# A change to a kernel

A Trainium2 kernel in Tile for eight cores. Each change is traced through the code before it is run; then its result is given, and at the end why.

## The inputs

From the reference program:

~~~python
D_MODEL = 1024
BATCH = 1
SEQ = 512
DEPTH = 2
HEAD_DIM = 64
ROPE_THETA = 10000.0
LN_EPS = 1e-5
A_HEADS = 8
MOBA_BLOCK = 256
MOBA_TOPK = 3
MOBA_Q_CHUNK = 32
B_HEADS = 8
B_KV_HEADS = 2
SWA_WINDOW = 128
C_HEADS = 8
C_NOPE_DIM = 64
C_ROPE_DIM = 32
C_V_DIM = 64
C_KV_LATENT = 128
IDX_HEADS = 8
IDX_DIM = 32
DSA_TOPK = 256
DSA_Q_CHUNK = 128
D_HEADS = 8
SB_Q_BLOCK = 128
MIX_WIDTH = A_HEADS * HEAD_DIM + B_HEADS * HEAD_DIM
EVEN_SIZES = (A_HEADS * HEAD_DIM, A_HEADS * HEAD_DIM, A_HEADS * HEAD_DIM,
              B_HEADS * HEAD_DIM, B_KV_HEADS * HEAD_DIM, B_KV_HEADS * HEAD_DIM, MIX_WIDTH)
ODD_SIZES = (C_HEADS * C_NOPE_DIM, C_HEADS * C_ROPE_DIM, C_KV_LATENT, C_ROPE_DIM,
             IDX_HEADS * IDX_DIM, IDX_DIM, IDX_HEADS,
             D_HEADS * HEAD_DIM, D_HEADS * HEAD_DIM, D_HEADS * HEAD_DIM, MIX_WIDTH)
EVEN_IN = sum(EVEN_SIZES)
ODD_IN = sum(ODD_SIZES)
DEEPNORM_ALPHA = (2 * DEPTH) ** 0.25
DEEPNORM_BETA = (8 * DEPTH) ** -0.25
def setup_float32(seed: int = 0) -> dict:
    key = jax.random.key(0)
    ks = jax.random.split(key, 13)
    n_even = (DEPTH + 1) // 2
    n_odd = DEPTH // 2
    def nrm(k, shape, s):
        return jax.random.normal(k, shape, jnp.float32) * s
    return {
        'x': nrm(ks[0], (BATCH, SEQ, D_MODEL), 1.0),
        'c': nrm(ks[1], (BATCH, D_MODEL), 1.0),
        'w_ada': nrm(ks[2], (DEPTH, D_MODEL, 3 * D_MODEL), 0.1 * D_MODEL ** -0.5),
        'b_ada': nrm(ks[3], (DEPTH, 3 * D_MODEL), 0.01),
        'w_in_even': nrm(ks[4], (n_even, D_MODEL, EVEN_IN), D_MODEL ** -0.5),
        'sink_logits': nrm(ks[5], (n_even, B_HEADS), 1.0),
        'w_in_odd': nrm(ks[6], (n_odd, D_MODEL, ODD_IN), D_MODEL ** -0.5),
        'kv_norm_g': 1.0 + nrm(ks[7], (n_odd, C_KV_LATENT), 0.02),
        'w_uk': nrm(ks[8], (n_odd, C_HEADS, C_KV_LATENT, C_NOPE_DIM), C_KV_LATENT ** -0.5),
        'w_uv': nrm(ks[9], (n_odd, C_HEADS, C_KV_LATENT, C_V_DIM), C_KV_LATENT ** -0.5),
        'w_out': nrm(ks[10], (DEPTH, MIX_WIDTH, D_MODEL), MIX_WIDTH ** -0.5 * DEEPNORM_BETA),
        'ln_g': 1.0 + nrm(ks[11], (DEPTH, D_MODEL), 0.02),
        'ln_b': nrm(ks[12], (DEPTH, D_MODEL), 0.02),
    }
def setup_float32(seed=0):
    import zlib
    import numpy as np
    out = dict(_drawn_inputs(seed))
    spreads = {}
    factors = {'b_ada': 8.0, 'sink_logits': 8.0, 'kv_norm_g': 8.0, 'w_uk': 2.813}
    for name, (base, spread) in spreads.items():
        noise = np.random.default_rng([zlib.crc32(name.encode()), seed]).standard_normal(out[name].shape)
        drawn = base * np.exp(spread * noise) if base else spread * noise
        out[name] = __import__('jax').numpy.asarray(drawn.astype(out[name].dtype))
    for name, factor in factors.items():
        out[name] = (out[name] * factor).astype(out[name].dtype)
    return out
def setup_inputs():
    return {k: jnp.asarray(v).astype(jnp.bfloat16) for k, v in setup_float32(0).items()}
~~~

## The kernel

This version passes the check below. Parts that the changes do not touch are left out, as marked.

~~~python
import ml_dtypes
import numpy as np
import concourse.bass as bass
from concourse import mybir
ACT = mybir.ActivationFunctionType
ALU = mybir.AluOpType
AX = mybir.AxisListType
BF = mybir.dt.bfloat16
FH = mybir.dt.float16
F32 = mybir.dt.float32
CORES = ("core_a", "core_b", "hbm")
ALPHA = 4.0 ** 0.25
EPS = 1e-5
BIG = 1e9
def input_shard_spec():
    return {
        "w_ada": (None, None, CORES),
        "b_ada": (None, CORES),
        "sink_logits": (None, CORES),
    }
def _tables():
    t = {}
# ... lines 23 to 67 left out
    cols.append(np.tile(np.arange(1, 9), (128, 1)))
# ... lines 69 to 72 left out
def kernel(tc, ins, outs):
    nc = tc.nc
    RG = [list(range(8))]
    tb = {n: nc.inline_tensor(np.ascontiguousarray(a), name="tb_" + n) for n, a in _tables().items()}
    pid = nc.sync.partition_id()
    V, S, T, P = nc.vector, nc.scalar, nc.tensor, nc.gpsimd
    SYNC = mybir.DependencyInfo(mybir.DependencyClass.Sync, mybir.DependencyReason.DATA)
# ... lines 80 to 86 left out
    ):
        S.preload_act_table_set("natural_log_exp_and_others")
        gates = []
        def dma(out, in_):
            d = nc.sync.dma_start(out=out, in_=in_)
            for g in gates:
                tc.add_manual_dep(d.ins, g.ins.name, SYNC, reason="order of the loads")
            return d
        def gate_loads(*insts):
            gates[:] = list(insts)
        def sb(shape, dt, name, tag=None):
            return kp.tile(shape, dt, name=name, tag=tag or name)
# ... lines 99 to 108 left out
        def bcast(out, in_, sem, **kw):
            inc = cc.remote_dma_broadcast_einops(out, in_, remote_sem=cc.sems[sem], **kw)
            cc.wait_inc(cc.sems[sem], inc, acquire=[out])
# ... lines 112 to 132 left out
        def warm(rhs, n):
            dmy = pd.tile([128, 512], F32, name="dmy", tag="dmy")
            for _ in range(n):
                T.matmul(dmy[:, 0:rhs.shape[1]], lhsT=ones[0:rhs.shape[0], 0:128], rhs=rhs, start=True, stop=True)
        def fill(bank, rhs, n):
            for _ in range(n):
                T.matmul(bank[:, 0:rhs.shape[1]], lhsT=ones[:, 0:128], rhs=rhs, start=True, stop=True)
        def silu_parts(cl, w, nm, p1=128):
            e = wp.tile([128, w], F32, name="e" + nm, tag="e%d" % w)
            S.activation(e[0:p1, :], cl, ACT.Exp, scale=-1.0)
            S.activation(e[0:p1, :], e[0:p1, :], ACT.Ln, bias=1.0)
            s = wp.tile([128, w], FH, name="s" + nm, tag="s%d" % w)
            S.activation(s[0:p1, :], e[0:p1, :], ACT.Exp, scale=-1.0)
            return s
        E = mybir.EngineType
# ... lines 148 to 150 left out
        pr0 = pt.tile([128, 16], BF, name="pr0", tag="t")
# ... lines 152 to 159 left out
        def ada_send(l, recv, sem):
            ps = pt.tile([128, 4], F32, name="pada", tag="t")
            for j in range(3):
                for k in range(8):
                    T.matmul(ps[:, j:j + 1], lhsT=wada[l][:, k, 128 * j:128 * j + 128], rhs=cond[:, k:k + 1], start=(k == 0), stop=(k == 7))
            pay = sb([128, 3], F32, "adapay%d" % l)
            last = V.tensor_tensor(pay[:], ps[:, 0:3], r0[:, 8 + 3 * l:11 + 3 * l], ALU.add)
            bcast(recv[:], pay[:], sem, repeat="R p f -> S p R f")
            return last
        def ada_mod(l, recv):
            mod = recv[:].rearrange("p a b -> p (a b)")
            sc1 = sb([128, 8], F32, "sc1_%d" % l)
            V.tensor_scalar(sc1[:], mod[:, 8:16], 1.0, None, ALU.add)
            g1 = sb([128, 8], F32, "g1_%d" % l)
            V.tensor_scalar(g1[:], mod[:, 16:24], 1.0, None, ALU.add)
            return mod[:, 0:8], sc1, g1
# ... lines 176 to 207 left out
        OQN, OQR, OCKV, OCKR, OIQ, OIK, OIW, ODQ, ODK, ODV, OG = np.cumsum([0, 512, 256, 128, 32, 256, 32, 8, 512, 512, 512]).tolist()
# ... lines 209 to 243 left out
        for kk in range(4):
            px = pm.tile([128, 2, 512], BF, name="px", tag="mm")
# ... lines 246 to 261 left out
        def proj(w, M, rhs_of, name):
            ps = pm.tile([128, 512], F32, name=name, tag="mm")
            for k in range(8):
                T.matmul(ps[0:M, :], lhsT=w[:, k, 0:M], rhs=rhs_of(k), start=(k == 0), stop=(k == 7))
            return ps
        def rope(out, ps, swap, cos, sin, nm):
            raw = wp.tile([128, 512], FH, name="raw" + nm)
            S.copy(raw[:], ps[:])
            sw = pt.tile([128, 512], F32, name="sw" + nm, tag="t")
            T.matmul(sw[:], lhsT=swap, rhs=raw[:], start=True, stop=True)
            t1 = wp.tile([128, 512], FH, name="t1" + nm)
            V.tensor_tensor(t1[:], raw[:], cos, ALU.mult)
            t2 = wp.tile([128, 512], FH, name="t2" + nm)
            V.tensor_tensor(t2[:], sw[:], sin, ALU.mult)
            V.tensor_tensor(out, t1[:], t2[:], ALU.add)
        def gate_silu(ps, nm, p1=128):
            cl = wp.tile([128, 512], FH, name="cl" + nm, tag="clg")
            V.tensor_scalar(cl[0:p1, :], ps[0:p1, :], -40.0, None, ALU.max)
            s = silu_parts(cl[0:p1, :], 512, nm, p1)
            g = sb([128, 512], FH, "gate" + nm)
            V.tensor_tensor(g[0:p1, :], cl[0:p1, :], s[0:p1, :], ALU.mult)
            return g
# ... lines 284 to 287 left out
        def rope_a(ps):
            raw = wp.tile([128, 512], FH, name="rawa")
            S.copy(raw[:], ps[:])
            return raw
        def rope_b(raw):
            sw = pt.tile([128, 512], F32, name="swa", tag="t")
            T.matmul(sw[:], lhsT=swap64, rhs=raw[:], start=True, stop=True)
            return sw
        ropet = sb([128, 4, 512], FH, "ropet", "zc")
        def rope_c(o, raw, sw, i):
            V.tensor_tensor(ropet[:, i, :], raw[:], cos, ALU.mult)
            V.tensor_tensor(ropet[:, i + 1, :], sw[:], sin, ALU.mult)
            V.tensor_tensor(o, ropet[:, i, :], ropet[:, i + 1, :], ALU.add)
# ... lines 301 to 304 left out
        pk = pm.tile([128, 512], F32, name="pk", tag="mm")
# ... lines 306 to 313 left out
        pg = pd.tile([128, 512], F32, name="pg", tag="dmy")
# ... lines 315 to 319 left out
        clg = wp.tile([128, 512], FH, name="cl0", tag="clg")
        V.tensor_scalar(clg[:], pg[:], -40.0, None, ALU.max)
        eg0 = wp.tile([128, 512], F32, name="eg0", tag="e512")
        S.activation(eg0[:], clg[:], ACT.Exp, scale=-1.0)
        psv = pd.tile([128, 4, 128], F32, name="psv", tag="dmy")
        def psv_mm(t):
            for k in range(8):
                T.matmul(psv[:, t, :], lhsT=hT[:, k, 128 * t:128 * t + 128], rhs=wv[:, k, :], start=(k == 0), stop=(k == 7))
        def gated(oT, src, gate, t, p0, p1):
            return V.tensor_tensor(
                oT[p0:p1, 4 * (t % 2):4 * (t % 2) + 4, t // 2, :],
                src.rearrange("p (s b) -> p s b", b=32),
                gate[p0:p1, 128 * t:128 * t + 128].rearrange("p (s b) -> p s b", b=32),
                ALU.mult,
            )
        A = [dict() for _ in range(4)]
        sm_ = sb([128, 8], F32, "sm_")
        def f_S(t):
# ... lines 338 to 343 left out
            sA = d["sA"] = po.tile([128, 512], F32, name="sA1", tag="o") if t == 1 else pm.tile([128, 512], F32, name="sA", tag="mm")
            T.matmul(sA[:, 0:nA], lhsT=qT[0:64, q0:q0 + 128], rhs=kT[0:64, 0:nA], start=True, stop=False)
            T.matmul(sA[:, q0:nA], lhsT=ident, rhs=caus, start=False, stop=True)
            sB = d["sB"] = pt.tile([128, 512], F32, name="sB1", tag="t") if t == 1 else pm.tile([128, 512], F32, name="sB", tag="mm")
# ... lines 348 to 352 left out
        def f_MX(t):
            d = A[t]
            mx = sb([128, 2], F32, "mx%d" % t)
            nb = d["nb"] = sb([128, 2], F32, "nb%d" % t)
            V.tensor_reduce(mx[:, 0:1], d["sA"][:, 0:d["nA"]], AX.X, ALU.max)
            V.tensor_reduce(mx[:, 1:2], d["sB"][:, 0:d["nB"] + 1], AX.X, ALU.max)
            V.tensor_scalar(nb[:], mx[:], -0.125, None, ALU.mult)
        def f_EX(t):
            d = A[t]
            nA, nB, nb = d["nA"], d["nB"], d["nb"]
            pe = d["pe"] = sb([128, nA + nB + 2], FH, "pe%d" % t)
            sm = sm_[:, 2 * t:2 * t + 2]
            S.activation(pe[:, 0:nA], d["sA"][:, 0:nA], ACT.Exp, bias=nb[:, 0:1], scale=0.125, accum_out=sm[:, 0:1])
            S.activation(pe[:, nA:nA + nB + 1], d["sB"][:, 0:nB + 1], ACT.Exp, bias=nb[:, 1:2], scale=0.125, accum_out=sm[:, 1:2])
        def f_TP(t):
            d = A[t]
            pT = d["pT"] = pt.tile([128, 6, 128], FH, name="pT", tag="t")
            for j in range((d["nA"] + d["nB"]) // 128):
                T.transpose(pT[:, j, :], d["pe"][:, 128 * j:128 * j + 128], identh[:])
        def f_EV(t, act=False):
            d = A[t]
            ja, jb = d["nA"] // 128, (d["nA"] + d["nB"]) // 128
            pTs = d["pTs"] = sb([128, jb, 128], FH, "pTs%d" % t)
            (S.copy if act else V.tensor_copy)(pTs[:], d["pT"][:, 0:jb, :])
            d.update(ja=ja, jb=jb)
        def f_PV(t):
            d = A[t]
            ja, jb = d["ja"], d["jb"]
            oo = d["oo"] = pm.tile([128, 2, 64], F32, name="oo", tag="mm")
            for j in range(ja, jb):
                T.matmul(oo[:, 1, :], lhsT=d["pTs"][:, j, :], rhs=vv[:, d["k0"] // 128 + j - ja, 64:128], start=(j == ja), stop=(j == jb - 1))
            for j in range(ja):
                T.matmul(oo[:, 0, :], lhsT=d["pTs"][:, j, :], rhs=vv[:, j, 0:64], start=(j == 0), stop=(j == ja - 1))
        def f_RN(t):
            d = A[t]
            on = d["on"] = sb([128, 2, 64], FH, "on%d" % t)
            V.tensor_tensor(on[:], d["oo"][:], rc[:, 2 * t:2 * t + 2].unsqueeze(2).to_broadcast([128, 2, 64]), ALU.mult)
        def f_TO(t):
            T.transpose(ot[:, t, :], A[t]["on"][:].rearrange("p a b -> p (a b)"), identh[:])
        def f_GT(t):
            return gated(oT0, ot[:, t, :], gate0, t, 0, 128)
# ... lines 394 to 420 left out
        rc = sb([128, 8], F32, "rc")
# ... lines 422 to 425 left out
        sg0 = wp.tile([128, 512], FH, name="sg0", tag="s512")
        S.activation(sg0[:], eg0[:], ACT.Exp, scale=-1.0)
        ot = po.tile([128, 4, 128], FH, name="ot", tag="o")
# ... lines 429 to 457 left out
        pr1 = pt.tile([128, 32], BF, name="pr1", tag="t")
# ... lines 459 to 461 left out
        pxo = pt.tile([128, 8, 64], BF, name="pxo", tag="t")
# ... lines 463 to 478 left out
        for k in range(8):
            if k % 2 == 0:
                yps = pm.tile([128, 2, 64], F32, name="yps", tag="mm")
# ... lines 482 to 484 left out
        st = pt.tile([128, 2, 64], F32, name="st", tag="t")
        for i in range(4):
# ... lines 487 to 489 left out
            (V.tensor_copy if i == 3 else S.copy)(zz[:, c, 0, :], z32[:, c, :])
            S.activation(zz[:, c, 1, :], z32[:, c, :], ACT.Square, scale=1.0 / 16)
            for k in range(2 * i, 2 * i + 2):
                T.matmul(st[:].rearrange("p a b -> p (a b)"), lhsT=lnones[:], rhs=zz[:, k, :, :].rearrange("p a b -> p (a b)"), start=(k == 0), stop=(k == 7))
        warm(wo0[:, 0, 0:512], 14)
        def rstd_of(out, var):
            S.activation(out, var, ACT.Ln, bias=eps[:])
            S.activation(out, out, ACT.Exp, scale=-0.5)
# ... lines 498 to 510 left out
        h32 = sb([128, 8, 64], F32, "h32")
        hL = sb([128, 8, 64], FH, "hL")
        hLo = sb([128, 8, 64], FH, "hLo")
        c0_, c1_ = slice(0, 4), slice(4, 8)
# ... lines 515 to 525 left out
        V.tensor_tensor(h32[:, c1_], h32[:, c1_], B1[:, c1_].unsqueeze(2).to_broadcast([128, 4, 64]), ALU.add)
        S.copy(hL[:, c0_], h32[:, c0_])
        V.tensor_copy(hL[:, c1_], h32[:, c1_])
        V.tensor_tensor(hLo[:, c1_], h32[:, c1_], hL[:, c1_], ALU.subtract)
        V.tensor_tensor(hLo[:, c0_], h32[:, c0_], hL[:, c0_], ALU.subtract)
        hs = (hL, hLo)
        def hr_send(hf):
            bcast(hR[hf][:], hL[:, 4 * hf:4 * hf + 4, :].rearrange("p k (a b) -> p k a b", a=2), 3 + 5 * hf, repeat="R p k a b -> S p k a R b")
        hr_send(0)
        P.tensor_tensor(xn[:, c1_], z32[:, c1_], varb, ALU.mult)
        w_ckr = sb([128, 8, 4, 32], BF, "w_ckr")
        P.tensor_copy(w_ckr[:], w_ckr1[:].unsqueeze(2).to_broadcast([128, 8, 4, 32]))
        pay = sb([128, 4, 64], FH, "pay")
        p1 = pm.tile([128, 64], F32, name="p1", tag="mm")
        p2s = [pm.tile([128, 2, 64], F32, name="p2", tag="mm") for _ in range(2)]
        def proj_half(out, lhs_of, hl):
            for k in range(8):
                T.matmul(out, lhsT=lhs_of(k), rhs=hs[hl][:, k, :], start=(hl == 0 and k == 0), stop=(hl == 1 and k == 7))
        def ro_a(ps, n, nm, dt=F32):
            raw = sb([128, n, 64], dt, "raw" + nm)
            S.copy(raw[:], ps)
            return raw
        def ro_b(raw, n, nm, dt=F32):
            sw = pt.tile([128, n, 64], F32, name="sw" + nm, tag="t")
            T.matmul(sw[:].rearrange("p a b -> p (a b)"), lhsT=(swap32f[:] if dt == F32 else swap32), rhs=raw[:].rearrange("p a b -> p (a b)"), start=True, stop=True)
            return sw
        def ro_c1(raw, n, nm, dt=F32):
            t1 = sb([128, n, 64], dt, "t1" + nm)
            V.tensor_tensor(t1[:], raw[:], own32[:, 0:64].unsqueeze(1).to_broadcast([128, n, 64]), ALU.mult)
            return t1
        def ro_c2(t1, sw, n, nm, dt=F32, out=None):
            t2 = sb([128, n, 64], dt, "t2" + nm)
            V.tensor_tensor(t2[:], sw[:], own32[:, 64:128].unsqueeze(1).to_broadcast([128, n, 64]), ALU.mult)
            V.tensor_tensor(t1[:] if out is None else out, t1[:], t2[:], ALU.add)
        def w_iq_of(u):
            return lambda k: w_iq[:, k, u, :, :].rearrange("p d c -> p (d c)")
# ... lines 562 to 565 left out
        proj_half(p2s[0][:, 0, :], w_iq_of(0), 1)
        rk1 = ro_a(p1[:].unsqueeze(1), 1, "k")
        tk1 = ro_c1(rk1, 1, "k")
        proj_half(p2s[0][:, 1, :], w_iq_of(1), 0)
        sk1 = ro_b(rk1, 1, "k")
        proj_half(p2s[0][:, 1, :], w_iq_of(1), 1)
        rqs, tqs, sqs = [], [], []
        rqs.append(ro_a(p2s[0][:], 2, "qa"))
        for hl in range(2):
            proj_half(p2s[1][:, 0, :], w_iq_of(2), hl)
        sqs.append(ro_b(rqs[0], 2, "qa"))
        for hl in range(2):
            proj_half(p2s[1][:, 1, :], w_iq_of(3), hl)
# ... lines 579 to 583 left out
        x1 = sb([128, 8, 64], FH, "x1")
        tqs.append(ro_c1(rqs[0], 2, "qa"))
        rqs.append(ro_a(p2s[1][:], 2, "qb"))
        piq = pt.tile([64, 8], F32, name="piq", tag="t")
        for hl in range(2):
            for k in range(8):
                T.matmul(piq[:], lhsT=hs[hl][:, k, :], rhs=w_iw[:, k, :], start=(hl == 0 and k == 0), stop=(hl == 1 and k == 7))
        sqs.append(ro_b(rqs[1], 2, "qb"))
        iws = sb([64, 8], F32, "iws")
        S.copy(iws[:], piq[:])
        p1b = pm.tile([128, 2, 64], F32, name="p1b", tag="mm")
        for k in range(8):
            T.matmul(p1b[:, 0, :], lhsT=w_ckv[:, k, :], rhs=hL[:, k, :], start=(k == 0), stop=(k == 7))
        piw = pt.tile([128, 8], F32, name="piw", tag="t")
        T.matmul(piw[:], lhsT=self_[:], rhs=iws[:], start=True, stop=True)
        for k in range(8):
            T.matmul(p1b[:, 1, :], lhsT=w_ckr[:, k].rearrange("p j c -> p (j c)"), rhs=hL[:, k, :], start=(k == 0), stop=(k == 7))
        pcq = pd.tile([128, 6, 64], F32, name="pcq", tag="dmy")
        def cq_r(u):
            for k in range(8):
                T.matmul(pcq[:, 4 + u, :], lhsT=w_cqr[:, k, 128 * u:128 * u + 128], rhs=hL[:, k, :], start=(k == 0), stop=(k == 7))
        def cq_n(u):
            for k in range(8):
                T.matmul(pcq[:, u, :], lhsT=w_cqn[:, k, 128 * u:128 * u + 128], rhs=hL[:, k, :], start=(k == 0), stop=(k == 7))
        psc = po.tile([128, 512], F32, name="psc", tag="o")
        t2q = sb([128, 4, 64], F32, "t2q")
        iqh = sb([128, 4, 64], FH, "iqh")
        def iq_add(i):
            c = slice(2 * i, 2 * i + 2)
            V.tensor_tensor(t2q[:, c], sqs[i][:], own32[:, 64:128].unsqueeze(1).to_broadcast([128, 2, 64]), ALU.mult)
            V.tensor_tensor(tqs[i][:], tqs[i][:], t2q[:, c], ALU.add)
            V.tensor_copy(iqh[64:128, c], tqs[i][64:128])
            for j in range(2):
                S.copy(bd[32 * j:32 * j + 32, c, j, :], tqs[i][32 * j:32 * j + 32])
        def iq_low(i):
            c = slice(2 * i, 2 * i + 2)
            for j in range(2):
                r_ = slice(64 + 32 * j, 96 + 32 * j)
                V.tensor_tensor(bd[r_, c, j, :], tqs[i][r_], iqh[r_, c], ALU.subtract)
        iq_add(0)
        tqs.append(ro_c1(rqs[1], 2, "qb"))
        iq_low(0)
        iwc = sb([128, 4], F32, "iwc")
        piwv = piw[:].rearrange("p (u j) -> p u j", j=2)
        for j in range(2):
            S.copy(iwc[64 * j:64 * j + 64, :], piwv[64 * j:64 * j + 64, :, j])
        iq_add(1)
        iq_low(1)
# ... lines 632 to 640 left out
        for k in range(8):
            P.tensor_scalar(x1[:, k, :], xn[:, k, :], r1[:, k:k + 1], r1[:, 8 + k:9 + k], ALU.mult, ALU.add)
        ckv_raw = sb([128, 64], F32, "ckv_raw")
        sqc = sb([128, 64], BF, "sqc")
        def flat(ap):
            return ap.rearrange("p a r b -> p (a r b)")
# ... lines 647 to 649 left out
        ckrT = flat(shR[:, 1])
        h1 = [flat(hR[k // 4][:, k % 4]) for k in range(8)]
        rls = []
        rlt = sb([128, 8, 512], FH, "rlt", "hT")
        def sc_qk(u):
            pr = pm.tile([128, 512], F32, name="prel", tag="mm")
            T.matmul(pr[:], lhsT=bd[:, u].rearrange("p h q -> p (h q)"), rhs=ikT, start=True, stop=False)
            T.matmul(pr[:], lhsT=bd[0:64, u].rearrange("p h q -> p (h q)"), rhs=ikT2[0:64, :], start=False, stop=True)
            rl, rl2 = rlt[:, u, :], rlt[:, 4 + u, :]
            S.activation(rl, pr[:], ACT.Relu)
            V.scalar_tensor_tensor(rl2, pr[:], 0.0, rl, ALU.max, ALU.subtract)
            rls.append((rl, rl2))
        def sc_hi(u):
            T.matmul(psc[:], lhsT=ssel[:, 0, u, :], rhs=rls[u][0], start=(u == 0), stop=False)
        def sc_lo(u):
            T.matmul(psc[:], lhsT=ssel[:, 1, u, :], rhs=rls[u][0], start=False, stop=False)
        def sc_l2(u):
            T.matmul(psc[:], lhsT=ssel[:, 0, u, :], rhs=rls[u][1], start=False, stop=(u == 3))
        for u in range(4):
            sc_qk(u)
            if u == 1:
                S.activation(sqc[:], p1b[:, 0, :], ACT.Square)
                S.copy(ckv_raw[:], p1b[:, 0, :])
                rr1 = ro_a(p1b[:, 1:2, :], 1, "r", FH)
        pms = pt.tile([128, 64], F32, name="pms", tag="t")
        T.matmul(pms[:], lhsT=ones[:, 0:128], rhs=sqc[:], start=True, stop=True)
        sr1 = ro_b(rr1, 1, "r", FH)
        sc_hi(0)
        sc_lo(0)
        sc_hi(1)
# ... lines 680 to 682 left out
        sc_lo(2)
        sc_hi(3)
        sc_l2(1)
        sc_lo(3)
        sc_l2(2)
        sc_l2(3)
        cq_r(0)
        cq_r(1)
        for u in range(4):
            cq_n(u)
        qn = sb([128, 4, 64], FH, "qn")
        rs = sb([128, 64], F32, "rs")
        S.activation(rs[:], pms[:], ACT.Ln, bias=eps[:], scale=1.0 / 128)
        S.activation(rs[:], rs[:], ACT.Exp, scale=-0.5)
        tr1 = ro_c1(rr1, 1, "r", FH)
        ro_c2(tr1, sr1, 1, "r", FH, pay[:, 3:4, :])
        shl = V.scalar_tensor_tensor(pay[:, 2, :], ckv_raw[:], r1[:, 16:17], rs[:], ALU.mult, ALU.mult)
        S.copy(qn[:], pcq[:, 0:4, :])
        rqc0 = ro_a(pcq[:, 4:6, :], 2, "c", FH)
        bcast(shR[:], pay[:, 2:4, :].rearrange("p k (a b) -> p k a b", a=2), 5, repeat="R p k a b -> S p k a R b")
        gate_loads(ikl)
        wuk = sb([128, 8, 64], BF, "wuk")
        dma(out=wuk[:], in_=ins["w_uk"][0].rearrange("h c d -> c h d"))
        w_d = sb([128, 8, 128], BF, "w_d", "wq")
        dma(out=w_d[:, :, 0:64], in_=wi[:, :, bass.ds(pid * 64 + ODQ, 64)])
# ... lines 708 to 718 left out
        def late_loads():
            dma(out=w_gc[:], in_=wi[:, :, OG:OG + 512])
            dma(out=wuv[:], in_=ins["w_uv"][0].rearrange("h c d -> c h d"))
            for hf in (1, 0):
                dma(out=wo1[:, 4 * hf:4 * hf + 4, :], in_=w1v[:, 4 * hf:4 * hf + 4, :])
            for hf in range(2):
                dma(out=lng1[64 * hf:64 * hf + 64, :], in_=ins["ln_g"][1:2, 512 * hf:512 * hf + 512].partition_broadcast(64))
                dma(out=lnb1[64 * hf:64 * hf + 64, :], in_=ins["ln_b"][1:2, 512 * hf:512 * hf + 512].partition_broadcast(64))
        late_loads()
        G = {}
        def pe_pd(k0):
            def f():
                if k0 == 0:
                    G["pd"] = pm.tile([128, 512], F32, name="pd", tag="mm")
                for k in range(k0, k0 + 4):
                    T.matmul(G["pd"][:], lhsT=w_d[:, k, :], rhs=h1[k], start=(k == 0), stop=(k == 7))
            return f
        def po_pd():
            dq = G["dq"] = sb([64, 512], FH, "dq")
            dk = G["dk"] = sb([64, 512], FH, "dk")
            S.activation(dq[:], G["pd"][0:64, :], ACT.Copy, scale=0.125)
            S.copy(dk[:], G["pd"][64:128, :])
        def pe_pg(k0, k1):
            def f():
                if k0 == 0:
                    G["pg"] = pm.tile([128, 512], F32, name="pgd", tag="mm")
                for k in range(k0, k1):
                    T.matmul(G["pg"][:], lhsT=w_gdv[:, k, :], rhs=h1[k], start=(k == 0), stop=(k == 7))
            return f
        def po_gs():
            G["dvT"] = sb([128, 512], FH, "dvT")
            S.copy(G["dvT"][:], G["pg"][:])
        def po_pg():
            gS = G["dvT"]
            cl = G["cl"] = wp.tile([128, 512], FH, name="cl1", tag="clg")
            V.tensor_scalar(cl[0:64, :], gS[0:64, :], -40.0, None, ALU.max)
        def pe_dv():
            pdv = G["pdv"] = pt.tile([128, 4, 64], FH, name="pdv", tag="t")
            for t in range(4):
                T.transpose(pdv[:, t, :], G["dvT"][64:128, 128 * t:128 * t + 128], identh[64:128, 64:128])
        def po_dv():
            dv = G["dv"] = sb([128, 4, 64], FH, "dv")
            S.copy(dv[:], G["pdv"][:])
        def po_g_parts():
            e = G["eg"] = wp.tile([128, 512], F32, name="eg1", tag="e512")
            sg = G["sg"] = wp.tile([128, 512], FH, name="sg1", tag="s512")
            cl = G["cl"][0:64, :]
            S.activation(e[0:64, :], cl, ACT.Exp, scale=-1.0)
            yield
            S.activation(e[0:64, :], e[0:64, :], ACT.Ln, bias=1.0)
            yield
            S.activation(sg[0:64, :], e[0:64, :], ACT.Exp, scale=-1.0)
            yield
        def po_gate():
            s_ = G["sg"]
            gD = G["gD"] = sb([64, 512], FH, "gD")
            P.tensor_tensor(gD[:], G["cl"][0:64, :], s_[0:64, :], ALU.mult)
# ... lines 776 to 778 left out
        def pe_z(i):
            def f():
                q0 = 128 * i
                n = 512 - q0
                pz = G["pz%d" % i] = pm.tile([128, 512], F32, name="pz", tag="mm")
                T.matmul(pz[:, 0:n], lhsT=G["dk"][:, q0:q0 + 128], rhs=G["dq"][:, q0:512], start=True, stop=False)
                T.matmul(pz[:, 0:128], lhsT=ident, rhs=sbm, start=False, stop=True)
            return f
        def po_zc(i):
            q0 = 128 * i
            n = 512 - q0
            V.tensor_scalar(zc[:, i, q0:512], G["pz%d" % i][:, 0:n], 40.0, -3000.0, ALU.min, ALU.max)
        def po_ez(i):
            q0 = 128 * i
            n = 512 - q0
            ez = wp.tile([128, 512], F32, name="ez", tag="ez")
            S.activation(ez[:, 0:n], zc[:, i, q0:512], ACT.Exp)
            return ez
        def po_ln(i, ez):
            q0 = 128 * i
            S.activation(sp[:, i, q0:512], ez[:, 0:512 - q0], ACT.Ln, bias=1.0)
        def po_sp(i):
            q0 = 128 * i
            n = 512 - q0
            ez = wp.tile([128, 512], F32, name="ez", tag="e512")
            S.activation(ez[:, 0:n], zc[:, i, q0:512], ACT.Exp)
            S.activation(sp[:, i, q0:512], ez[:, 0:n], ACT.Ln, bias=1.0)
        def pe_a(i):
            q0 = 128 * i
            n = 512 - q0
            if i == 3 or i == 0:
                G["pa%d" % i] = po.tile([128, 512], F32, name="pa", tag="o")
            elif i == 1:
                G["pa1"] = pd.tile([128, 512], F32, name="pa1", tag="dmy")
            pa = G["pa3"][:, 128:384] if i == 2 else G["pa%d" % i][:, 0:n]
            T.matmul(pa, lhsT=ident, rhs=zc[:, i, q0:512], start=True, stop=False)
            T.matmul(pa, lhsT=negtri, rhs=sp[:, i, q0:512], start=False, stop=(i == 3))
            for i2 in range(i + 1, 4):
                T.matmul(pa[:, 128 * i2 - q0:n], lhsT=mones[:], rhs=sp[:, i2, 128 * i2:512], start=False, stop=(i2 == 3))
        def po_a(i):
            n = {2: 384, 1: 384, 0: 512}[i]
            o = {2: 0, 1: 384, 0: 768}[i]
            S.activation(aT[:, o:o + n], G["pa%d" % (3 if i == 2 else i)][:, 0:n], ACT.Exp)
        def pe_pv():
            pod = G["pod"] = pd.tile([64, 512], F32, name="pod", tag="dmy")
            for i in range(4):
                q0 = 128 * i
                a0 = (768, 384, 128, 0)[i]
                T.matmul(pod[:, q0:512], lhsT=G["dv"][:, i, :], rhs=aT[:, a0:a0 + 512 - q0], start=(i == 0), stop=(i == 3), skip_group_check=True)
        def po_pv():
            oT1 = sb([64, 8, 2, 32], FH, "oT1")
            V.tensor_tensor(oT1[:].rearrange("p s a b -> p a s b"), G["pod"][:].rearrange("p (a s b) -> p a s b", a=2, s=8), G["gD"][:].rearrange("p (a s b) -> p a s b", a=2, s=8), ALU.mult)
            bcast(oR1[:], oT1[:].rearrange("p s a b -> p s (a b)"), 6, rearrange="R p S f -> S p R f")
        def pe_puk():
            pukT = G["pukT"] = pt.tile([128, 4, 128], BF, name="pukT", tag="t")
            for u in range(4):
                T.transpose(pukT[:, u, :], wuk[:, 2 * u:2 * u + 2, :].rearrange("p h d -> p (h d)"), ident)
        def po_puk():
            wukT = G["wukT"] = sb([128, 4, 128], BF, "wukT")
            S.copy(wukT[:], G["pukT"][:])
        G["qn"], G["rc"] = qn, rqc0
        def pe_ql():
            G["pql"] = []
            for e in range(2):
                pql = pm.tile([128, 4, 64], F32, name="pql", tag="mm")
                G["pql"].append(pql)
                for u in range(4):
                    T.matmul(pql[:, u, :], lhsT=G["wukT"][64 * e:64 * e + 64, u, :], rhs=G["qn"][64 * e:64 * e + 64, u, :], start=True, stop=True)
        def po_ql1():
            G["tc"] = sb([128, 2, 64], FH, "t1c")
            P.tensor_tensor(G["tc"][:], G["rc"][:], own32[:, 0:64].unsqueeze(1).to_broadcast([128, 2, 64]), ALU.mult)
            ql = G["ql"] = sb([128, 2, 8, 32], FH, "ql")
            for e in range(2):
                S.copy(ql[:].rearrange("p a (u e) b -> p a u e b", e=2)[:, :, :, e], G["pql"][e][:].rearrange("p u (a b) -> p a u b", a=2))
        def po_ql2():
            t2 = sb([128, 2, 64], FH, "t2c")
            V.tensor_tensor(t2[:], G["sc"][:], own32[:, 64:128].unsqueeze(1).to_broadcast([128, 2, 64]), ALU.mult)
            rc = sb([128, 2, 64], FH, "rqc")
            P.tensor_tensor(rc[:], G["tc"][:], t2[:], ALU.add)
            bdr = G["bdr"] = sb([128, 2, 2, 4, 32], FH, "bdr")
            for ht in range(2):
                P.tensor_tensor(
                    bdr[:, ht],
                    rc[:, ht, :].rearrange("p (a b) -> p a b", a=2).unsqueeze(2).to_broadcast([128, 2, 4, 32]),
                    blk4.unsqueeze(1).unsqueeze(3).to_broadcast([128, 2, 4, 32]),
                    ALU.mult,
                )
        def pe_kt():
            pkt = G["pkt"] = pt.tile([128, 4, 128], FH, name="pkt", tag="t")
            for j in range(4):
                T.transpose(pkt[:, j, :], ckvT[:, 128 * j:128 * j + 128], identh[:])
        def po_kt():
            ckt = G["ckt"] = sb([128, 4, 128], FH, "ckt")
            S.copy(ckt[:], G["pkt"][:])
        def pe_g(a, b):
            if a == 0:
                G["pgc"] = pd.tile([128, 256], F32, name="pgc", tag="dmy")
            for u in range(a, b):
                for k in range(8):
                    T.matmul(G["pgc"][:, 64 * u:64 * u + 64], lhsT=w_gc[:, k, 128 * u:128 * u + 128], rhs=hL[:, k, :], start=(k == 0), stop=(k == 7))
        def po_g1():
            G["clc"] = sb([128, 256], FH, "clgc")
            V.tensor_scalar(G["clc"][:], G["pgc"][:], -40.0, None, ALU.max)
        def po_g2():
            sgc = silu_parts(G["clc"][:], 256, "gc")
            gC = G["gC"] = sb([128, 4, 64], FH, "gC")
            P.tensor_tensor(gC[:].rearrange("p a b -> p (a b)"), G["clc"][:], sgc[:], ALU.mult)
        def pe_xg(name, src):
            for k in range(8):
                hf = 64 * (k // 4)
                cs = slice(128 * (k % 4), 128 * (k % 4) + 128)
                T.matmul(G[name][hf:hf + 64, cs], lhsT=src[:, k, :], rhs=ident, start=True, stop=True)
        def pe_gr():
            G["pgr"] = pt.tile([128, 512], F32, name="pgr", tag="t")
            pe_xg("pgr", gbc)
        def po_gr():
            G["gr"] = sb([128, 512], F32, "gr", "rope64")
            S.activation(G["gr"][:], G["pgr"][:], ACT.Identity, bias=1.0)
        def pe_x():
            G["pxr"] = pm.tile([128, 512], F32, name="pxr", tag="mm")
            pe_xg("pxr", x1)
        csc = 96.0 ** -0.5
        tiles = []
        def pe_s(a, ht):
            def f():
                n = 256 * (a + 1)
                ps = pm.tile([128, 512], F32, name="sC", tag="mm")[:, 0:n]
                T.matmul(ps, lhsT=G["ql"][:, a, 4 * ht:4 * ht + 4, :].rearrange("p h b -> p (h b)"), rhs=ckvT[:, 0:n], start=True, stop=False, skip_group_check=True)
                T.matmul(ps, lhsT=G["bdr"][:, ht, a].rearrange("p h b -> p (h b)"), rhs=ckrT[:, 0:n], start=False, stop=False, skip_group_check=True)
                tiles.append(dict(a=a, ht=ht, n=n, ps=ps))
            return f
        mn = sb([128, 1], F32, "mn")
        mxs = sb([128, 1], F32, "mxs")
        u32 = sb([128, 512], F32, "u32", "xo")
        junk = sb([128, 512], FH, "junk")
        pe_puk()
        G["sc"] = ro_b(G["rc"], 2, "c", FH)
        pe_pd(0)()
        pe_pd(4)()
        po_puk()
        pe_ql()
        pe_pg(0, 5)()
        V.tensor_scalar(u32[:], psc[:], 1.0, None, ALU.mult, ALU.min, accum_out=mn[:])
        V.tensor_reduce(mxs[:], psc[:], AX.X, ALU.max)
        po_pd()
        po_ql1()
        rng = sb([128, 2], F32, "rng")
        V.tensor_scalar(rng[:, 0:1], mxs[:], mn[:], 1e-30, ALU.subtract, ALU.max)
        V.reciprocal(rng[:, 1:2], rng[:, 0:1])
        inv = rng[:, 1:2]
        u16 = sb([128, 512], FH, "u16")
        V.scalar_tensor_tensor(u16[:], psc[:], inv, cm[:], ALU.mult, ALU.add)
# ... lines 931 to 938 left out
        S.activation(u32[:], u32[:], ACT.Identity, scale=inv)
        P.tensor_tensor(u32[:], u32[:], cm[:], ALU.add)
        dl = sb([128, 1], F32, "dl")
        S.activation(dl[:], lo[:, 0:1], ACT.Abs)
        S.activation(dl[:], dl[:], ACT.Identity, bias=1.0)
        def r0():
            pe_pg(5, 8)()
            pe_z(0)()
            pe_z(1)()
        def r1():
            G["fb"] = pt.tile([128, 512], F32, name="fb", tag="t")
            pe_z(2)()
            pe_z(3)()
            pe_kt()
            fill(G["fb"], h1[0], 4)
        def r2():
            pe_dv()
            pe_g(0, 4)
            G["fb"] = pt.tile([128, 512], F32, name="fb", tag="t")
        def r3():
            pe_s(1, 0)()
            pe_s(0, 0)()
            fill(G["fb"], h1[0], 1)
            pe_gr()
        def r4():
            pe_s(1, 1)()
            pe_s(0, 1)()
            fill(G["fb"], h1[0], 1)
        def d0():
            po_ql2()
            po_gs()
        def d1():
            po_zc(0)
            po_sp(0)
            po_kt()
        def d2():
            po_pg()
            gp = po_g_parts()
            next(gp)
            po_zc(1)
            e1 = po_ez(1)
            next(gp)
            po_ln(1, e1)
            next(gp)
            po_dv()
        def d3():
            po_zc(2)
            po_zc(3)
            e2, e3 = po_ez(2), po_ez(3)
            po_ln(2, e2)
            po_ln(3, e3)
            po_gate()
        def d4():
            po_gr()
            po_g1()
        pns = po.tile([128, 8], F32, name="pns", tag="o")
        pes, dvs = (r0, r1, r2, r3, r4), (d0, d1, d2, d3, d4)
        for i in range(5):
            if i < 3:
                for c in range(2):
# ... lines 999 to 1035 left out
        V.scalar_tensor_tensor(w32[:], u32[:], thr[:, 0:1], u32[:], ALU.is_lt, ALU.add)
        m8 = sb([128, 8], F32, "m8")
        V.max(out=m8[:], in_=w32[:])
        pe_a(3)
        pe_a(2)
        po_a(2)
        pe_a(1)
        po_a(1)
        pe_a(0)
        po_a(0)
        po_g2()
        j8 = sb([128, 8], F32, "j8")
        tv = sb([128, 1], F32, "tv")
# ... lines 1049 to 1053 left out
        def g_mask(d):
            a = d["a"]
            T.matmul(d["ps"], lhsT=negsel[32 * a:32 * a + 32, :], rhs=uns[32 * a:32 * a + 32, 0:d["n"]], start=False, stop=True, skip_group_check=True)
        nbC = sb([128, 4], F32, "nbC")
        smC = sb([128, 4], F32, "smC")
        rcC = sb([128, 4], F32, "rcC")
        mxC = sb([128, 4], F32, "mxC")
        def col(d, t):
            i = 2 * d["a"] + d["ht"]
            return t[:, i:i + 1]
        def g_max(d):
            V.tensor_reduce(col(d, mxC), d["ps"], AX.X, ALU.max)
        def g_nb(d):
            V.tensor_scalar(col(d, nbC), col(d, mxC), -csc, None, ALU.mult)
        def g_exp(d):
            i = 2 * d["a"] + d["ht"]
            d["pe"] = sb([128, 512], FH, "peC%d" % i)
            S.activation(d["pe"][:, 0:d["n"]], d["ps"], ACT.Exp, bias=col(d, nbC), scale=csc, accum_out=col(d, smC))
        def g_rc(d):
            V.reciprocal(col(d, rcC), col(d, smC))
        def g_dg(d):
            d["dg"] = sb([128, 128], FH, "dgC%d" % (2 * d["a"] + d["ht"]), "dgC%d" % d["a"])
            V.tensor_scalar(d["dg"][:], identh[:], col(d, rcC), None, ALU.mult)
        def g_tp(d):
            d["pT"] = pt.tile([128, 4, 128], F32, name="pTC", tag="t")
            for j in range(d["n"] // 128):
                T.matmul(d["pT"][:, j, :], lhsT=d["pe"][:, 128 * j:128 * j + 128], rhs=d["dg"][:], start=True, stop=True)
        def g_ev(d, eng):
            nb_ = d["n"] // 128
            d["pTs"] = sb([128, 4, 128], FH, "pTsC%d" % (2 * d["a"] + d["ht"]), (None, "gate0", None, "dvT")[2 * d["a"] + d["ht"]])
            (S.copy if eng is S else V.tensor_copy)(d["pTs"][:, 0:nb_, :], d["pT"][:, 0:nb_, :])
        def g_pv(d):
            nb_ = d["n"] // 128
            out = pol[:, d["a"], 4 * d["ht"]:4 * d["ht"] + 4, :].rearrange("p h b -> p (h b)")
            for j in range(nb_):
                T.matmul(out, lhsT=ckt[:, j, :], rhs=d["pTs"][:, j, :], start=(j == 0), stop=(j == nb_ - 1))
        t0, t1, t2, t3 = tiles
        pols = []
        def g_pol():
            pols.append(pm.tile([128, 2, 4, 32], F32, name="pol", tag="mm"))
        def g_pv(d):
            nb_ = d["n"] // 128
            out = pols[d["ht"]][:, d["a"]].rearrange("p h b -> p (h b)")
            for j in range(nb_):
                T.matmul(out, lhsT=ckt[:, j, :], rhs=d["pTs"][:, j, :], start=(j == 0), stop=(j == nb_ - 1))
        ol = sb([128, 8, 2, 32], FH, "ol")
        oC = sb([128, 4, 64], FH, "oC")
        def g_ol(ht):
            V.tensor_copy(ol[:, 4 * ht:4 * ht + 4].rearrange("p h a b -> p a h b"), pols[ht][:])
        def g_uv(ht):
            for h in range(4 * ht, 4 * ht + 4):
                p0 = 64 * (h % 2)
                T.matmul(puv[p0:p0 + 64, h // 2, :], lhsT=wuv[:, h, :], rhs=ol[:, h].rearrange("p a b -> p (a b)"), start=True, stop=True)
        def g_oc(ht):
            c = slice(2 * ht, 2 * ht + 2)
            V.tensor_tensor(oC[:, c], puv[:, c], G["gC"][:, c], ALU.mult)
        def g_py(us, lhs, first=False, last=False):
            for hf in range(2):
                for u in us:
                    T.matmul(py[64 * hf:64 * hf + 64, :], lhsT=lhs[:, u % 4, :], rhs=wo1[:, u, 512 * hf:512 * hf + 512], start=(first and u == us[0]), stop=(last and u == us[-1]), skip_group_check=True)
        for d in tiles:
            g_mask(d)
        oR1p = sb([128, 4, 64], FH, "oR1p")
        oR1v = oR1[:].rearrange("p (u e) f -> p u e f", e=2)
        fill(G["fb"], h1[0], 2)
        pe_pv()
        fill(G["fb"], h1[0], 3)
        g_max(t0)
        g_max(t1)
# ... lines 1123 to 1139 left out
        pu = po.tile([128, 512], F32, name="puv", tag="o")
        puv = pu[:, 0:256].rearrange("p (u f) -> p u f", u=4)
        g_ev(t0, S)
        g_ev(t1, S)
        fill(pu, h1[0], 1)
        pe_x()
        g_rc(t2)
# ... lines 1147 to 1158 left out
        py = pd.tile([128, 512], F32, name="py", tag="dmy")
# ... lines 1160 to 1178 left out
        pst = pt.tile([128, 2], F32, name="pst", tag="t")
# ... lines 1180 to 1202 left out
~~~

## The check

Each version is built for the chip and then run in the instruction-level simulator with its race detector on. The run must end, and the outputs must be finite and agree with the reference within bounds. A version can fail by a data race, a semaphore race, a deadlock, NaN or inf, wrong values, a read of memory that it has not written, or a refusal by the build. The simulator fills memory that was never written with NaN and refuses most reads of bytes that still belong to an earlier tile. Tile gives a tile its slot at its first write; tiles of one tag take their slots in the order in which the code first writes them, while other ready work may be reordered; a deadlock over slots is found when the kernel is built. The race detector takes semaphore waits and drains, with what follows from them, as order. Queue order serves between TensorE's matmuls and transposes, except in the row-tile case below; on another engine it does not order a compute instruction's write after an earlier compute instruction's read, whatever the distance. It also counts as data races, when nothing orders them, two engines on one PSUM bank and 32-partition quadrant, reads included; two matmuls from different row tiles of one tiling mode into one bank and quadrant; and two Pool instructions in which different Q7 cores both read or both write the same 16 partitions, the cores being counted from each operand's start partition. A wait on an engine's compute instruction covers its earlier compute instructions. Most reads of SBUF or PSUM bytes last written under another tensor's name are refused, padding included.

## Change 1, to the kernel above

~~~diff
--- before.py
+++ after.py
@@ -594,10 +594,10 @@
         p1b = pm.tile([128, 2, 64], F32, name="p1b", tag="mm")
         for k in range(8):
             T.matmul(p1b[:, 0, :], lhsT=w_ckv[:, k, :], rhs=hL[:, k, :], start=(k == 0), stop=(k == 7))
+        for k in range(8):
+            T.matmul(p1b[:, 1, :], lhsT=w_ckr[:, k].rearrange("p j c -> p (j c)"), rhs=hL[:, k, :], start=(k == 0), stop=(k == 7))
         piw = pt.tile([128, 8], F32, name="piw", tag="t")
         T.matmul(piw[:], lhsT=self_[:], rhs=iws[:], start=True, stop=True)
-        for k in range(8):
-            T.matmul(p1b[:, 1, :], lhsT=w_ckr[:, k].rearrange("p j c -> p (j c)"), rhs=hL[:, k, :], start=(k == 0), stop=(k == 7))
         pcq = pd.tile([128, 6, 64], F32, name="pcq", tag="dmy")
         def cq_r(u):
             for k in range(8):
@@ -665,12 +665,11 @@
             T.matmul(psc[:], lhsT=ssel[:, 1, u, :], rhs=rls[u][0], start=False, stop=False)
         def sc_l2(u):
             T.matmul(psc[:], lhsT=ssel[:, 0, u, :], rhs=rls[u][1], start=False, stop=(u == 3))
+        S.activation(sqc[:], p1b[:, 0, :], ACT.Square)
+        S.copy(ckv_raw[:], p1b[:, 0, :])
+        rr1 = ro_a(p1b[:, 1:2, :], 1, "r", FH)
         for u in range(4):
             sc_qk(u)
-            if u == 1:
-                S.activation(sqc[:], p1b[:, 0, :], ACT.Square)
-                S.copy(ckv_raw[:], p1b[:, 0, :])
-                rr1 = ro_a(p1b[:, 1:2, :], 1, "r", FH)
         pms = pt.tile([128, 64], F32, name="pms", tag="t")
         T.matmul(pms[:], lhsT=ones[:, 0:128], rhs=sqc[:], start=True, stop=True)
         sr1 = ro_b(rr1, 1, "r", FH)
@@ -686,10 +685,6 @@
         sc_lo(3)
         sc_l2(2)
         sc_l2(3)
-        cq_r(0)
-        cq_r(1)
-        for u in range(4):
-            cq_n(u)
         qn = sb([128, 4, 64], FH, "qn")
         rs = sb([128, 64], F32, "rs")
         S.activation(rs[:], pms[:], ACT.Ln, bias=eps[:], scale=1.0 / 128)
@@ -697,8 +692,6 @@
         tr1 = ro_c1(rr1, 1, "r", FH)
         ro_c2(tr1, sr1, 1, "r", FH, pay[:, 3:4, :])
         shl = V.scalar_tensor_tensor(pay[:, 2, :], ckv_raw[:], r1[:, 16:17], rs[:], ALU.mult, ALU.mult)
-        S.copy(qn[:], pcq[:, 0:4, :])
-        rqc0 = ro_a(pcq[:, 4:6, :], 2, "c", FH)
         bcast(shR[:], pay[:, 2:4, :].rearrange("p k (a b) -> p k a b", a=2), 5, repeat="R p k a b -> S p k a R b")
         gate_loads(ikl)
         wuk = sb([128, 8, 64], BF, "wuk")
@@ -836,20 +829,18 @@
         def po_puk():
             wukT = G["wukT"] = sb([128, 4, 128], BF, "wukT")
             S.copy(wukT[:], G["pukT"][:])
-        G["qn"], G["rc"] = qn, rqc0
         def pe_ql():
-            G["pql"] = []
+            G["pql"] = pm.tile([128, 2, 4, 64], F32, name="pql", tag="mm")
             for e in range(2):
-                pql = pm.tile([128, 4, 64], F32, name="pql", tag="mm")
-                G["pql"].append(pql)
                 for u in range(4):
-                    T.matmul(pql[:, u, :], lhsT=G["wukT"][64 * e:64 * e + 64, u, :], rhs=G["qn"][64 * e:64 * e + 64, u, :], start=True, stop=True)
-        def po_ql1():
+                    T.matmul(G["pql"][:, e, u, :], lhsT=G["wukT"][64 * e:64 * e + 64, u, :], rhs=qn[64 * e:64 * e + 64, u, :], start=True, stop=True)
+        def po_tc():
             G["tc"] = sb([128, 2, 64], FH, "t1c")
             P.tensor_tensor(G["tc"][:], G["rc"][:], own32[:, 0:64].unsqueeze(1).to_broadcast([128, 2, 64]), ALU.mult)
+        def po_ql1():
             ql = G["ql"] = sb([128, 2, 8, 32], FH, "ql")
             for e in range(2):
-                S.copy(ql[:].rearrange("p a (u e) b -> p a u e b", e=2)[:, :, :, e], G["pql"][e][:].rearrange("p u (a b) -> p a u b", a=2))
+                S.copy(ql[:].rearrange("p a (u e) b -> p a u e b", e=2)[:, :, :, e], G["pql"][:, e].rearrange("p u (a b) -> p a u b", a=2))
         def po_ql2():
             t2 = sb([128, 2, 64], FH, "t2c")
             V.tensor_tensor(t2[:], G["sc"][:], own32[:, 64:128].unsqueeze(1).to_broadcast([128, 2, 64]), ALU.mult)
@@ -911,17 +902,18 @@
         mxs = sb([128, 1], F32, "mxs")
         u32 = sb([128, 512], F32, "u32", "xo")
         junk = sb([128, 512], FH, "junk")
-        pe_puk()
-        G["sc"] = ro_b(G["rc"], 2, "c", FH)
         pe_pd(0)()
         pe_pd(4)()
+        pe_puk()
         po_puk()
-        pe_ql()
+        cq_r(0)
+        cq_r(1)
+        po_pd()
+        G["rc"] = ro_a(pcq[:, 4:6, :], 2, "c", FH)
+        po_tc()
         pe_pg(0, 5)()
         V.tensor_scalar(u32[:], psc[:], 1.0, None, ALU.mult, ALU.min, accum_out=mn[:])
         V.tensor_reduce(mxs[:], psc[:], AX.X, ALU.max)
-        po_pd()
-        po_ql1()
         rng = sb([128, 2], F32, "rng")
         V.tensor_scalar(rng[:, 0:1], mxs[:], mn[:], 1e-30, ALU.subtract, ALU.max)
         V.reciprocal(rng[:, 1:2], rng[:, 0:1])
@@ -942,54 +934,55 @@
         S.activation(dl[:], lo[:, 0:1], ACT.Abs)
         S.activation(dl[:], dl[:], ACT.Identity, bias=1.0)
         def r0():
+            G["sc"] = ro_b(G["rc"], 2, "c", FH)
             pe_pg(5, 8)()
             pe_z(0)()
             pe_z(1)()
         def r1():
-            G["fb"] = pt.tile([128, 512], F32, name="fb", tag="t")
+            for u in range(4):
+                cq_n(u)
             pe_z(2)()
             pe_z(3)()
+        def r2():
             pe_kt()
-            fill(G["fb"], h1[0], 4)
-        def r2():
             pe_dv()
-            pe_g(0, 4)
-            G["fb"] = pt.tile([128, 512], F32, name="fb", tag="t")
+            pe_ql()
+            pe_g(0, 2)
         def r3():
             pe_s(1, 0)()
+            pe_g(2, 4)
             pe_s(0, 0)()
-            fill(G["fb"], h1[0], 1)
-            pe_gr()
         def r4():
+            G["fb"] = pt.tile([128, 512], F32, name="fb", tag="t")
             pe_s(1, 1)()
             pe_s(0, 1)()
-            fill(G["fb"], h1[0], 1)
+            pe_gr()
         def d0():
             po_ql2()
             po_gs()
         def d1():
             po_zc(0)
             po_sp(0)
-            po_kt()
+            S.copy(qn[:], pcq[:, 0:4, :])
         def d2():
             po_pg()
-            gp = po_g_parts()
-            next(gp)
+            gp = G["gp"] = po_g_parts()
             po_zc(1)
             e1 = po_ez(1)
-            next(gp)
+            po_ql1()
             po_ln(1, e1)
-            next(gp)
             po_dv()
+            po_kt()
         def d3():
             po_zc(2)
             po_zc(3)
             e2, e3 = po_ez(2), po_ez(3)
             po_ln(2, e2)
             po_ln(3, e3)
+            for _ in range(3):
+                next(G["gp"])
             po_gate()
         def d4():
-            po_gr()
             po_g1()
         pns = po.tile([128, 8], F32, name="pns", tag="o")
         pes, dvs = (r0, r1, r2, r3, r4), (d0, d1, d2, d3, d4)
@@ -1039,6 +1032,7 @@
         pe_a(3)
         pe_a(2)
         po_a(2)
+        po_gr()
         pe_a(1)
         po_a(1)
         pe_a(0)
~~~

### Trace

1. The hunks in diff order.
 - Head: the `p1b[:, 1, :]` group (tag "mm") now precedes `piw` (tag "t").
 - Scores: the three ScalarE reads of `p1b` move from `u == 1` to before `sc_qk(0)`.
 - After `sc_l2(3)`: `cq_r` and `cq_n` (`pcq`, tag "dmy") leave. The copy to `qn` and `rqc0` leave too.
 - `pe_ql`: two "mm" tiles `[128, 4, 64]` become one, `[128, 2, 4, 64]`. `po_tc` is split from `po_ql1`, which now indexes `G["pql"][:, e]`.
 - Lead-in: order is `pe_pd`, `pe_puk`, `po_puk`, `cq_r`, `po_pd`, `ro_a` into `G["rc"]`, `po_tc`, `pe_pg(0, 5)`.
 - `r0`..`r4` and `d0`..`d4`: `ro_b` goes to r0, `cq_n` to r1, `pe_ql` to r2. `pe_g` is split over r2 and r3; `fb` and `pe_gr` go to r4. The `qn` copy goes to d1, `po_ql1` and `po_kt` to d2, and the gate steps to d3.
 - `po_gr` moves from d4 to after `po_a(2)`.

2. Head and scores. Both `p1b` groups run k = 0..7 with `start=(k == 0)`. Group 1's start clears the bank's bits after group 0 has finished. The Trainium skill says on its PSUM page that `first_mm` clears bits and not data, so columns 0..63 keep their sums. All of `p1b` is written before `sqc`, `ckv_raw` and `rr1` read it, and `ro_a` is defined by then. These reads now end before any `prel` tile is written, so `p1b` is live for less time. Closed.

3. `pcq` and the "dmy" slot. Does anything read it too early? `cq_r(0)` and `cq_r(1)` write `pcq[:, 4]` and `pcq[:, 5]`, and then `G["rc"] = ro_a(pcq[:, 4:6, :], ...)` reads both. `cq_n(0..3)` in r1 writes columns 0..3, and d1 copies them to `qn`. Each group is complete when the next one's start clears the bits. The tile takes 6*64*4 = 1536 bytes, one bank. The next "dmy" tile is `pgc`, first written by `pe_g(0, 2)` in r2, whose slot wait is met by the d1 copy. The driver that calls `pes[i]` and `dvs[i]` is partly left out; with r(i) then d(i), as the unchanged pairs of names require, this holds.

4. The names. `G["rc"]` is set before `po_tc` and before r0's `ro_b`. `G["sc"]` is set in r0 and `G["tc"]` in the lead-in, both before d0's `po_ql2`. `G["wukT"]` is set by `po_puk` and `qn` is written in d1, both before r2's `pe_ql`. `G["ql"]` is set in d2, before r3's `pe_s`. `G["gp"]` is set in d2, and d3 advances it three times over three yields. All writers come first.

5. "mm" slots. The four `sC` tiles stay live together until `g_mask`, so at least four slots are needed. First writes run `pd`, `pgd`, `pz0`, `pz1`, `pz2`, `pz3`, `pql`, then four `sC`. With four slots, `pz2` takes the slot of `pd`, freed by `po_pd`. `pz3` takes that of `pgd`, freed by `po_gs` in d0. `pql` takes that of `pz0`, freed by `po_zc(0)` in d1. The `sC` tiles follow `pz1` (d2), `pz2` and `pz3` (d3) and `pql` (d2). In r3 two `sC` tiles need `pz1` and one more slot. In order of release, `pql` is freed by `po_ql1` in d2, so r3 can have the slots of `pz1` and `pql`. r4 then has `pz2` and `pz3` from d3. No cycle.

6. "t" slots. The order is `pukT`, `swc`, `pkt`, `pdv`, `pgr`, `fb`. `fb` is created in r4 but no fill follows there, so its first write is the printed `fill(G["fb"], h1[0], 2)` after `g_mask`. In the code `po_gr`, which reads `pgr`, stands before that fill. Whether a left-out line uses `fb` earlier cannot be told.

7. `pe_ql`, the matmuls. The new lines are `G["pql"] = pm.tile([128, 2, 4, 64], F32, ...)` and `T.matmul(G["pql"][:, e, u, :], lhsT=G["wukT"][64 * e:64 * e + 64, u, :], rhs=qn[64 * e:64 * e + 64, u, :], start=True, stop=True)`. The tile takes 2*4*64*4 = 2048 bytes, exactly one bank.
 - e = 0, u = 0: operands on partitions 0..63, output on all 128 partitions, bytes 0..255.
 - e = 0, u = 3: partitions 0..63, output bytes 768..1023.
 - e = 1, u = 0: partitions 64..127, output on all 128 partitions, bytes 1024..1279 of the same bank.
 - e = 1, u = 3: partitions 64..127, output bytes 1792..2047.

8. Is the boundary between e = 0 and e = 1 a row-tile conflict? K is 64 in both halves and both write all 128 output partitions, so the tiling mode is the same, 64 rows. The TensorE page of the Trainium skill takes the row tile from the start partition of `lhsT` and `rhs`, so e = 0 is at row 0 and e = 1 is at row 64. The PSUM page says different row tiles cannot access one bank at the same time and that software must synchronise them. It reports collision errors, or silently wrong sums, when two such writes meet in one bank and quadrant. Here both halves write all four quadrants of one bank.

9. Does anything order them? Disjoint columns do not help, since the rule goes by bank and quadrant. Semaphore waits could, but e = 1, u = 0 has the same inputs as e = 0: `wukT` comes from one `S.copy`, and `qn` from one `S.copy` in d1. Both have been waited for by the time e = 0, u = 0 runs. No other engine acts between u = 3 and the next matmul, and only TensorE writes the bank there. Between TensorE instructions only queue order is left, and it does not serve across row tiles. Before the change, each e had its own `pql` tile, hence its own bank, so the two row tiles never met in one. The pair is therefore unordered on any schedule that keeps these eight matmuls.

10. The rest. `po_ql1` reads `[:, e]` views of the same tile after the matmuls, and the result shapes match. `pe_g` in two calls keeps complete groups in `pgc`. The three `next` calls before `po_gate` write `eg` and `sg` in order. `po_tc` is a Pool op on SBUF operands only, all starting at partition 0. `po_gr` still follows `pe_gr`, and no printed line reads its result. None of these raises a second fault.

11. Weighing. The order of names, the slot rotation and the moved reads of `pcq` hold as far as the printed lines go. The merged `pql` bank does not: matmuls of row tile 0 and row tile 64 write the same bank and quadrants back to back with nothing between them. The values could come out right, yet the detector counts the pair. The forecast is a data race at `pe_ql` in r2.

Verdict before the run: it fails with a data race (chance of passing: 5 in 100).

### Result

The version failed with a data race.

~~~text
concourse.bass_interp.WorkerRaceCondition: Worker process crashed during simulation: 1 (exit code 1), 2 (exit code 1), 3 (exit code 1), 5 (exit code 1), 7 (exit code 1), 8 (exit code 1)
Worker 1 raised bass_rust.PsumBankConflict: PSUM bank conflict (core 0): PE WRITE(pql_1201) and the earlier PE WRITE(pql_1201) both use PSUM bank 2, partitions 0-31, and nothing orders them: the earlier instruction is PE instruction #1098 and engine PE is only synchronized with PE instructions through #1062. PSUM collision: two Tensor Engine matmuls from different row tiles (stationary operands at SBUF partitions 0 and 64, tiling mode 64x128) write the same PSUM bank quadrant (partitions 0-127 and 0-127) without ordering. The PE array runs different row tiles of one tiling mode concurrently; o [cut]
Prior Instruction I-1205 :  PE Matmult out=[dt.float32@pql_1201_set+192:[[512, 128], [1, 64]]] in=[dt.float16@qn_996_set+192:[[256, 64], [1, 64]], dt.bfloat16@wukT_1050_set+384:[[512, 64], [1, 128]]] start_tensor_calc=True stop_tensor_calc=True tile_size=(64, 128) tile_position=(0, 0) ldweights=False  layer=timed_kernel
Current Instruction I-1206 :  PE Matmult out=[dt.float32@pql_1201_set+256:[[512, 128], [1, 64]]] in=[dt.float16@qn_996_set+16384:[[256, 64], [1, 64]], dt.bfloat16@wukT_1050_set+32768:[[512, 64], [1, 128]]] start_tensor_calc=True stop_tensor_calc=True tile_size=(64, 128) tile_position=(64, 0) ldweights=False  layer=timed_kernel
Prior Instruction Traceback:
File "kernel.py", line 1015, in kernel
pes[i]()
File "kernel.py", line 949, in r2
pe_ql()
File "kernel.py", line 836, in pe_ql
T.matmul(G["pql"][:, e, u, :], lhsT=G["wukT"][64 * e:64 * e + 64, u, :], rhs=qn[64 * e:64 * e + 64, u, :], start=True, stop=True)
E
~~~

## Trying a fix

Steps 7 to 9 of the trace found this fault: instructions I-1205 and I-1206 are `pe_ql` with e = 0, u = 3 and e = 1, u = 0, at tile positions (0, 0) and (64, 0), both writing `pql_1201` in bank 2. The repair needs one bank per row tile.

~~~diff
--- before.py
+++ after.py
@@ -831,8 +831,10 @@
             S.copy(wukT[:], G["pukT"][:])
         def pe_ql():
-            G["pql"] = pm.tile([128, 2, 4, 64], F32, name="pql", tag="mm")
+            G["pql"] = []
             for e in range(2):
+                pql = pm.tile([128, 4, 64], F32, name="pql", tag="mm")
+                G["pql"].append(pql)
                 for u in range(4):
-                    T.matmul(G["pql"][:, e, u, :], lhsT=G["wukT"][64 * e:64 * e + 64, u, :], rhs=qn[64 * e:64 * e + 64, u, :], start=True, stop=True)
+                    T.matmul(pql[:, u, :], lhsT=G["wukT"][64 * e:64 * e + 64, u, :], rhs=qn[64 * e:64 * e + 64, u, :], start=True, stop=True)
         def po_tc():
             G["tc"] = sb([128, 2, 64], FH, "t1c")
@@ -841,5 +843,5 @@
             ql = G["ql"] = sb([128, 2, 8, 32], FH, "ql")
             for e in range(2):
-                S.copy(ql[:].rearrange("p a (u e) b -> p a u e b", e=2)[:, :, :, e], G["pql"][:, e].rearrange("p u (a b) -> p a u b", a=2))
+                S.copy(ql[:].rearrange("p a (u e) b -> p a u e b", e=2)[:, :, :, e], G["pql"][e][:].rearrange("p u (a b) -> p a u b", a=2))
         def po_ql2():
             t2 = sb([128, 2, 64], FH, "t2c")
~~~

Both `pql` tiles are live until `po_ql1`, so their row tiles write different banks. The new risk is one more `mm` tile. With four slots, the second `pql` likely waits for `po_zc(1)`, which stands later in the code but needs only `pz1`, so no cycle forms. The four `sC` tiles can then follow the two `pql` tiles, `pz2` and `pz3`. A second race hidden by the first remains possible, but none is visible. Chance of passing: 83 in 100.

The patched version passed the check.

The pass confirms that the race at `pe_ql` is gone and that two live `pql` tiles cause no deadlock over slots; the patched version was not run on a chip. The patch cures the fault: each row tile has its own bank. It gives up the packing of both halves into one bank. With four slots, a number not printed, the second half would wait for `po_zc(1)`. The try's word "needs" is too strong: a wait that orders the second half after the first would also do.

## Why change 1 failed

The deciding rule is in the message and on the PSUM page of the Trainium skill: different row tiles of one tiling mode may not access one bank at the same time, and software must order them. Before the change, each `e` had its own `pql` tile and so its own bank.

The hazard is real on silicon too: for such colliding writes the page gives error 1004 from four fp32 columns per matmul, and these have 64.

The trace in hindsight. The forecast was right, and steps 7 to 9 decided it. The message names exactly the boundary pair that step 7 computed.

One clause of step 2 is too strong: the ScalarE reads of `p1b` come before the `prel` writes in the code, but nothing printed makes them end before any `prel` tile is written; only a `prel` tile that takes the slot of `p1b` must wait for them.

The driver's order in step 3 rested on left-out lines; the traceback shows `pes[i]()` calling r2. The slot rotation in step 5 assumed four slots, since the size of `pm` is not printed, and it counted one `pql` tile; the patched version has two, and it built and ran. Step 6 left open whether an unseen line uses `fb`. The failing run stopped at `pe_ql`, but the patched version ran to the end with every other line of the change in place, so no second fault was hidden behind the race.

To carry over. When a change merges PSUM tiles written by matmuls whose operands start at different partitions, check whether different row tiles of one tiling mode now write one bank and quadrant with no wait that orders them; disjoint columns and TensorE queue order do not protect them.
